# Final output job of the last layer split into two column halves, so that matmul, residual add and store overlap at the kernel's tail

A Trainium2 kernel in raw Bass, reviewed for correctness before it was run.

## The reference

~~~python
import math
import jax, jax.numpy as jnp
from jax import lax
import numpy as np
D_MODEL = 1024
BATCH = 1
SEQ = 512
DEPTH = 2
CHUNK = 64
EPS = 1e-6
ROPE_THETA = 10000.0
A_WIDTH = 512
A_GROUPS = 4
A_GROUP_DIM = A_WIDTH // A_GROUPS
A_BLOCK = 128
B_HEADS = 4
B_HEAD_DIM = 128
B_WIDTH = B_HEADS * B_HEAD_DIM
IDX_HEADS = 8
IDX_DIM = 64
TOPK_MAX = 256
Q_BLOCK = 128
SPLIT_SIZES = (A_WIDTH, A_WIDTH, A_WIDTH,
               B_WIDTH, B_WIDTH, B_WIDTH, B_WIDTH,
               IDX_HEADS * IDX_DIM, IDX_DIM, IDX_HEADS,
               D_MODEL, D_MODEL)
IN_WIDTH = sum(SPLIT_SIZES)
kernel_name = "hybrid_gmlp_dsa_gated_trunk"
def rms_norm(x, g):
    x32 = x.astype(jnp.float32)
    y = x32 * lax.rsqrt(jnp.mean(x32 * x32, axis=-1, keepdims=True) + EPS)
    return (y * g.astype(jnp.float32)).astype(x.dtype)
def layer_norm(x, g, b):
    x32 = x.astype(jnp.float32)
    mu = jnp.mean(x32, axis=-1, keepdims=True)
    xc = x32 - mu
    y = xc * lax.rsqrt(jnp.mean(xc * xc, axis=-1, keepdims=True) + EPS)
    return (y * g.astype(jnp.float32) + b.astype(jnp.float32)).astype(x.dtype)
def rope_tables(s, dim, dtype):
    pos = jnp.arange(s, dtype=jnp.float32)
    inv = ROPE_THETA ** (-jnp.arange(0, dim, 2, dtype=jnp.float32) / dim)
    ang = pos[:, None] * inv[None, :]
    return jnp.cos(ang).astype(dtype), jnp.sin(ang).astype(dtype)
def apply_rope(x, cos, sin):
    x1, x2 = jnp.split(x, 2, axis=-1)
    c = cos[:, None, :]
    s = sin[:, None, :]
    return jnp.concatenate([x1 * c - x2 * s, x1 * s + x2 * c], axis=-1)
def split_columns(proj):
    points = []
    acc = 0
    for size in SPLIT_SIZES[:-1]:
        acc += size
        points.append(acc)
    return jnp.split(proj, points, axis=-1)
def spatial_gating_branch(u, v, z, ws, bs, ln_g, ln_b):
    b, s, _ = u.shape
    v = layer_norm(v, ln_g, ln_b)
    chunk_id = jnp.arange(A_BLOCK) // CHUNK
    mask = chunk_id[None, :] <= chunk_id[:, None]
    w = jnp.where(mask[None], ws, jnp.zeros_like(ws))
    vb = v.reshape(b, s // A_BLOCK, A_BLOCK, A_GROUPS, A_GROUP_DIM)
    mixed = jnp.einsum('gij,bnjgc->bnigc', w, vb) + bs.T[:, :, None]
    return u * mixed.reshape(b, s, A_WIDTH) * jax.nn.silu(z)
def sparse_attention_branch(q, k, v, qi, ki, wi, topk):
    b, s, h, dh = q.shape
    nb = s // Q_BLOCK
    key_chunk = jnp.arange(s) // CHUNK
    ki32 = ki.astype(jnp.float32)
    gather = jax.vmap(lambda arr, ix: arr[ix])
    att_scale = B_HEAD_DIM ** -0.5
    idx_scale = (IDX_DIM ** -0.5) * (IDX_HEADS ** -0.5)
    def block(args):
        n, qb, qib, wib = args
        q_chunk = (n * Q_BLOCK + jnp.arange(Q_BLOCK)) // CHUNK
        admissible = key_chunk[None, :] <= q_chunk[:, None]
        logits = jnp.einsum('bqhd,bsd->bqhs', qib.astype(jnp.float32), ki32)
        score = jnp.einsum('bqh,bqhs->bqs', wib.astype(jnp.float32), jax.nn.relu(logits)) * idx_scale
        score = jnp.where(admissible[None], score, -jnp.inf)
        _, idx = lax.top_k(score, topk)
        valid = key_chunk[idx] <= q_chunk[None, :, None]
        kg = gather(k, idx)
        vg = gather(v, idx)
        att = jnp.einsum('bqhd,bqkhd->bqhk', qb, kg).astype(jnp.float32) * att_scale
        att = jnp.where(valid[:, :, None, :], att, -jnp.inf)
        p = jax.nn.softmax(att, axis=-1).astype(v.dtype)
        return jnp.einsum('bqhk,bqkhd->bqhd', p, vg)
    to_blocks = lambda t: jnp.moveaxis(t.reshape((b, nb, Q_BLOCK) + t.shape[2:]), 1, 0)
    out = lax.map(block, (jnp.arange(nb), to_blocks(q), to_blocks(qi), to_blocks(wi)))
    return jnp.moveaxis(out, 0, 1).reshape(b, s, h * dh)
def setup_inputs(seed: int = 0) -> dict:
    key = jax.random.key(seed)
    ks = jax.random.split(key, 16)
    f32 = jnp.float32
    nrm = lambda k, shape, scale: jax.random.normal(k, shape, f32) * scale
    return {
        "x": jax.random.normal(ks[0], (BATCH, SEQ, D_MODEL), f32),
        "norm_g": 1.0 + nrm(ks[1], (DEPTH, D_MODEL), 0.02),
        "w_in": nrm(ks[2], (DEPTH, D_MODEL, IN_WIDTH), D_MODEL ** -0.5),
        "gate_b": nrm(ks[3], (DEPTH, 2, D_MODEL), 0.02),
        "a_ln_g": 1.0 + nrm(ks[4], (DEPTH, A_WIDTH), 0.02),
        "a_ln_b": nrm(ks[5], (DEPTH, A_WIDTH), 0.02),
        "a_ws": nrm(ks[6], (DEPTH, A_GROUPS, A_BLOCK, A_BLOCK), A_BLOCK ** -0.5),
        "a_bs": 1.0 + nrm(ks[7], (DEPTH, A_GROUPS, A_BLOCK), 0.02),
        "q_norm_g": 1.0 + nrm(ks[8], (DEPTH, B_HEAD_DIM), 0.02),
        "k_norm_g": 1.0 + nrm(ks[9], (DEPTH, B_HEAD_DIM), 0.02),
        "w_oa": nrm(ks[10], (DEPTH, A_WIDTH, D_MODEL), A_WIDTH ** -0.5),
        "w_ob": nrm(ks[11], (DEPTH, B_WIDTH, D_MODEL), B_WIDTH ** -0.5),
        "w_out": nrm(ks[12], (DEPTH, D_MODEL, D_MODEL), D_MODEL ** -0.5),
    }
def reference(x, norm_g, w_in, gate_b, a_ln_g, a_ln_b, a_ws, a_bs, q_norm_g, k_norm_g,
              w_oa, w_ob, w_out):
    b, s, _ = x.shape
    topk = min(TOPK_MAX, s // 4)
    cos_q, sin_q = rope_tables(s, B_HEAD_DIM, x.dtype)
    cos_i, sin_i = rope_tables(s, IDX_DIM, x.dtype)
    for l in range(DEPTH):
        h = rms_norm(x, norm_g[l])
        proj = jnp.einsum('bsd,de->bse', h, w_in[l])
        (a_u, a_v, a_z, b_q, b_k, b_v, b_z, i_q, i_k, i_w, g_a, g_b) = split_columns(proj)
        y_a = spatial_gating_branch(jax.nn.gelu(a_u), jax.nn.gelu(a_v), a_z,
                                    a_ws[l], a_bs[l], a_ln_g[l], a_ln_b[l])
        q = apply_rope(rms_norm(b_q.reshape(b, s, B_HEADS, B_HEAD_DIM), q_norm_g[l]), cos_q, sin_q)
        k = apply_rope(rms_norm(b_k.reshape(b, s, B_HEADS, B_HEAD_DIM), k_norm_g[l]), cos_q, sin_q)
        v = b_v.reshape(b, s, B_HEADS, B_HEAD_DIM)
        qi = apply_rope(i_q.reshape(b, s, IDX_HEADS, IDX_DIM), cos_i, sin_i)
        ki = apply_rope(i_k[:, :, None, :], cos_i, sin_i)[:, :, 0, :]
        att = sparse_attention_branch(q, k, v, qi, ki, i_w, topk)
        y_b = att * jax.nn.silu(b_z)
        o_a = jnp.einsum('bse,ed->bsd', y_a, w_oa[l])
        o_b = jnp.einsum('bse,ed->bsd', y_b, w_ob[l])
        merged = jax.nn.sigmoid(g_a + gate_b[l, 0]) * o_a + jax.nn.sigmoid(g_b + gate_b[l, 1]) * o_b
        x = x + jnp.einsum('bsd,de->bse', merged, w_out[l])
    return x
_drawn_inputs = setup_inputs
def setup_inputs(seed=0):
    import zlib
    import numpy as np
    out = dict(_drawn_inputs(seed))
    spreads = {}
    factors = {'norm_g': 3.473,
     'gate_b': 8.0,
     'a_ln_g': 8.0,
     'a_ln_b': 8.0,
     'a_bs': 8.0,
     'q_norm_g': 8.0,
     'k_norm_g': 8.0}
    for name, (base, spread) in spreads.items():
        noise = np.random.default_rng([zlib.crc32(name.encode()), seed]).standard_normal(out[name].shape)
        drawn = base * np.exp(spread * noise) if base else spread * noise
        out[name] = __import__('jax').numpy.asarray(drawn.astype(out[name].dtype))
    for name, factor in factors.items():
        out[name] = (out[name] * factor).astype(out[name].dtype)
    return out
~~~

## The kernel before

This version passed the check below.

Parts that the change does not touch are left out, as marked.

~~~python
from contextlib import ExitStack
import concourse.bass as bass
import numpy as np
from concourse import mybir
from concourse.alu_op_type import AluOpType as ALU
F32 = mybir.dt.float32
F32R = mybir.dt.float32r
ACT = mybir.ActivationFunctionType
AX = mybir.AxisListType
P = 128
DEPTH, SEQ, D = 2, 512, 1024
CHUNK = 64
EPS = 1e-6
ROPE_THETA = 10000.0
A_WIDTH, A_GROUPS = 512, 4
HEADS, DH = 4, 128
IH, ID = 8, 64
TOPK = min(256, SEQ // 4)
SPLITS = dict(u=A_WIDTH, va=A_WIDTH, za=A_WIDTH, q=HEADS * DH, k=HEADS * DH, vb=HEADS * DH, zb=HEADS * DH,
              iq=IH * ID, ik=ID, iw=IH, ga=D, gb=D)
COL = dict(zip(SPLITS, np.cumsum([0] + list(SPLITS.values())[:-1]).tolist()))
IN_WIDTH = sum(SPLITS.values())
TILES = SEQ // P
ORDER = [1, 0, 3, 2]
assert TOPK >= P
KD = D // P
W512 = 512
SMALL = ID + IH
INDEX = IH * ID + SMALL
ROT_I = (IH + 1) * ID
ATT_SCALE = DH ** -0.5
IDX_SCALE = ID ** -0.5 * IH ** -0.5
FILL = -(2.0 ** 126)
TAKEN = -(2.0 ** 127)
SILU_HALF = 0.5
GROUPS = [
# ... lines 37 to 45 left out
N_PARAMS = 5
TOKEN_MAJOR = {"iq", "k", "q", "vb", "va", "out"}
FIRST_JOB = np.cumsum([0] + [g[3] for g in GROUPS]).tolist()
NJOBS = FIRST_JOB[-1]
NQ = 4
RAW = 4
WARM_UP = 18
GBANKS = 3
SEVEN = 14
UNIT_FIRST = np.cumsum([0] + [SEVEN if g[3] == SEVEN else NQ for g in GROUPS]).tolist()
UNITS = UNIT_FIRST[-1]
PRODUCTS = ["a11", "a12", "s5", "s6", "s3", "s4", "a22"]
W_BLOCK = {"a11": (0, 0), "a12": (1, 0), "s5": (0, 1), "s6": (1, 1), "s3": (1, 1), "s4": (0, 1), "a22": (1, 0)}
W_ADDS = {"s5", "s3", "s4", "a22"}
W_HOME = {"a11": (0, 0), "a12": (0, 1), "s5": (1, 0), "s6": (1, 1), "s3": (0, 0), "s4": (1, 0), "a22": (1, 1)}
SUM_BANK = {"a11": (1, 2), "a12": (7, 3), "s5": (5, 6), "s6": (5, 6), "s3": (1, 2), "s4": (1, 2), "a22": (1, 2)}
OPENS = {"a11", "a12", "s5"}
GOES_TO = {"a11": (0, 0, 1), "a12": (0, 0, 1), "s5": (1, 1, -1), "s6": (0, 1, -1), "s3": (0, 1, -1), "s4": (1, 1, -1),
           "a22": (1, 0, 1)}
HALF_K = KD // 2
OUT_G = len(GROUPS) - 1
GB_G, OA_G, GA_G = OUT_G - 2, OUT_G - 3, OUT_G - 4
OUT_U = UNIT_FIRST[OUT_G]
assert GROUPS[GB_G][0] == "gb" and GROUPS[GA_G][0] == "ga" and SEVEN == 2 * len(PRODUCTS)
SEVENS = (GA_G, GB_G, OUT_G)
GATE_PRODUCTS = ["a11", "a12", "s5", "s3", "s6", "s4", "a22"]
H_ROUNDED = ["s5", "s3", "s6", "s4"]
GATE_HOME = {
    GA_G: {"a11": (0, 0), "a12": (0, 1), "s5": (1, 0), "s6": (1, 1), "s3": (0, 0), "s4": (1, 0), "a22": (0, 1)},
    GB_G: {"a11": (1, 0), "a12": (0, 1), "s5": (0, 0), "s6": (1, 1), "s3": (1, 0), "s4": (0, 0), "a22": (0, 1)}}
GATE_UNITS = dict(scalar=[0, 1, 3, 5], vector=[1, 2, 5, 7])
LATE_GATE_UNITS = dict(scalar=[0, 0, 2, 2, 3, 4, 6, 7, 8, 8], vector=[0, 1, 2, 3, 4, 4, 7, 7, 8, 9])
OB_UNITS = dict(scalar=[9, 9, 10, 11], vector=[10, 10, 11, 12])
LATE_UNITS = dict(scalar=[-1, 0, 1, 1, 4, 5, 6, 7, 9, 9], vector=[-1, 1, 2, 3, 5, 6, 7, 8, 9, 10])
def jobs_of(name):
    return [FIRST_JOB[g] + j for g in range(len(GROUPS)) if GROUPS[g][0] == name for j in range(GROUPS[g][3])]
JOB_IQ, JOB_K, JOB_Q, JOB_VB, JOB_VA, JOB_U, JOB_ZB, JOB_ZA, JOB_GA, JOB_OA, JOB_GB, JOB_OB, JOB_OUT = (
    jobs_of(n) for n in ("iq", "k", "q", "vb", "va", "u", "zb", "za", "ga", "oa", "gb", "ob", "out"))
PLAIN = JOB_OUT[0]
GATE_BANKS = ((0, 2), (1, 6))
OA_BANKS = [2, 6, 0, 1, 2, 0, 1, 6]
OB_BANKS = [2, 0, 1, 2, 0, 1, 2, 0]
JOB_GATES = JOB_GA + JOB_GB
# ... lines 89 to 102 left out
FREED = [0, 1, 2, 6]
BANK_USE = {n: sum(bank_of(m) == bank_of(n) for m in range(n) if takes_bank(m)) for n in range(PLAIN)}
BANK_USES = {b: sum(bank_of(n) == b for n in range(PLAIN) if takes_bank(n)) + (b in (1, 2)) for b in FREED}
GATED = [(d, half) for first, half in ((0, 0), (4, 0), (4, 1), (0, 1)) for d in range(first, first + 4)]
GATE_DONE = {d: max(i + 1 for i, (e, _) in enumerate(GATED) if e == d) for d in range(KD)}
def job_of(name, pos):
    return PLAIN + 2 * PRODUCTS.index(name) + pos
def tiles_of_job(n):
# ... lines 111 to 114 left out
TILE_DONE = {t: max(n - PLAIN + 1 for n in JOB_OUT if tiles_of_job(n)[2] == t) for t in range(TILES)}
assert [TILE_DONE[t] for t in ORDER] == [9, 10, 13, 14]
AFTER_QI = {JOB_IQ[t] + 2: t for t in range(TILES)}
AFTER_K = {JOB_K[t] + 2: t for t in range(TILES)}
AFTER_Q = {JOB_Q[t] + 2: t for t in range(TILES)}
IDX_STEPS = [(b, h) for b in range(1, TILES) for h in range(IH)]
AFTER_IDX = {6 + n // 2: [n - n % 2, n - n % 2 + 1] for n in range(len(IDX_STEPS))}
AFTER_WS = JOB_VA[2]
LN_TILES = {JOB_ZB[0]: [0, 1], JOB_ZB[1]: [2, 3]}
AFTER_MIX = {JOB_ZB[3]: [0, 1], JOB_ZA[0]: [2, 3]}
ATT_STEPS = [(h, b) for b in range(TILES) for h in range(HEADS)]
_slots = JOB_ZA[2:3] + JOB_GA[::2] + JOB_OA[::2] + JOB_GB[0:11:2]
AFTER_ATT = {_slots[i]: i for i in range(len(ATT_STEPS) + 2)}
SPLIT_YB = {JOB_GB[11]: [0, 1], JOB_GB[12]: [2, 3]}
assert min(SPLIT_YB) > max(AFTER_ATT)
X_AFTER = {2: [1], 4: [2], 5: [3]}
ROUNDS = TOPK // 8
H_PARTS = ["-a22 hi to s5", "-a22 lo beside", "a12 hi to s6", "-a11 hi to s3", "-a11 lo beside", "a22 hi to s4"]
H_PARTS_AFTER = {JOB_VB[2]: 0, JOB_VB[3]: 1, JOB_VA[0]: 2, JOB_VA[1]: 3, JOB_VA[3]: 4, JOB_ZA[1]: 5}
H_TERMS = {"s5": 3, "s3": 2, "s6": 2, "s4": 2}
H_SIGN = {"s5": -1.0, "s3": 1.0, "s6": -1.0, "s4": -1.0}
H_HI_AFTER = {JOB_ZA[3]: "s5", JOB_GA[0]: "s3", JOB_GA[2]: "s6", JOB_GA[4]: "s4"}
H_LO_AFTER = {JOB_GA[1]: "s5", JOB_GA[3]: "s3", JOB_GA[5]: "s6", JOB_GA[7]: "s4"}
TOPK_SLOTS = {10: [(1, 1)], 11: [(1, 1)], 12: [(1, 2)], 13: [(1, 2)], 14: [(1, 2)], 15: [(1, 3)], 16: [(1, 3)],
# ... lines 139 to 141 left out
class Signal:
    def __init__(self, ctx, nc, name, per_layer, seeded=True):
        self.sem, self.per = ctx.enter_context(nc.semaphore(name)), per_layer
# ... lines 145 to 147 left out
class Steps:
    def __init__(self, ctx, nc, name):
        self.sem, self.n, self.waited = ctx.enter_context(nc.semaphore(name)), 0, 0
# ... lines 151 to 164 left out
def trunk(nc, x, norm_g, w_in, gate_b, a_ln_g, a_ln_b, a_ws, a_bs, q_norm_g, k_norm_g, w_oa, w_ob, w_out,
          ident, rope_cs, out):
    ctx = ExitStack()
    with ctx:
        def sb(name, shape, dt=F32, keep=ctx):
            return keep.enter_context(nc.sbuf_tensor(name, shape, dt))
# ... lines 171 to 260 left out
        bank = [ctx.enter_context(nc.psum_tensor(f"bank{i}", [P, W512], F32)) for i in range(8)]
        def sig(name, per, seeded=True):
            return Signal(ctx, nc, name, per, seeded)
        s_x0 = [ctx.enter_context(nc.semaphore(f"x_in{t}")) for t in range(TILES)]
        s_small_in = sig("small_weights_in", 16, False)
        s_norm0 = ctx.enter_context(nc.semaphore("first_norm_in"))
        s_norm = ctx.enter_context(nc.semaphore("second_norm_in"))
# ... lines 268 to 270 left out
        s_wraw = [ctx.enter_context(nc.semaphore(f"weights_raw{i}")) for i in range(RAW)]
        s_wadd = [ctx.enter_context(nc.semaphore(f"weights_added{i}")) for i in range(RAW)]
# ... lines 273 to 276 left out
        s_init = ctx.enter_context(nc.semaphore("tiles_initialised"))
        s_zero = ctx.enter_context(nc.semaphore("zero_tile_written"))
# ... lines 279 to 319 left out
        s_hpart = sig("h_part_copied", len(H_PARTS))
        s_hterm = {name: sig(f"h_term_added_{name}", 16 * n, False) for name, n in H_TERMS.items()}
        s_hshi = sig("h_sum_hi_written", 4)
        s_hslo = sig("h_sum_lo_written", 4)
# ... lines 324 to 329 left out
        s_qk = sig("scores", len(ATT_STEPS))
        s_max = sig("score_max", len(ATT_STEPS))
        s_exp = sig("exponentials", len(ATT_STEPS))
        s_rowinv = sig("row_sum_inverse", len(ATT_STEPS))
        s_prob = sig("probs_scaled", len(ATT_STEPS))
        s_pt = sig("probs_transposed", len(ATT_STEPS))
        s_ptc = sig("probs_t_copied", len(ATT_STEPS))
        s_pv = sig("attended", len(ATT_STEPS))
        s_yb = sig("yb_ready", TILES)
        s_ybhi = sig("yb_hi_written", HEADS)
        s_yblo = sig("yb_lo_written", HEADS)
        s_xback = sig("x_reloaded", 16, False)
        s_res = sig("residual_added", len(JOB_OUT))
        s_s5 = sig("s5_pair_made", HALF_K // 2)
        s_s5hi = sig("s5_pair_hi_written", HALF_K // 2)
        s_s5lo = sig("s5_pair_lo_written", HALF_K // 2)
        s_s6 = sig("s6_s3_made", 1)
        s_s4 = sig("s4_made", 1)
        s_shi3 = sig("s6_s3_s4_hi_written", 3)
        s_slo3 = sig("s6_s3_s4_lo_written", 3)
        s_out = ctx.enter_context(nc.semaphore("out_stored"))
        s_stash = sig("x_stashed_tiles_01", 16, False)
        s_stash2 = sig("x_stashed_tiles_23", 16, False)
        s_eye = ctx.enter_context(nc.semaphore("identity_in"))
        vec = Steps(ctx, nc, "vector_steps")
        act_ = Steps(ctx, nc, "scalar_steps")
        poo = Steps(ctx, nc, "gpsimd_steps")
        def seed(engine, *signals):
            for s in signals:
                engine.sem_inc(s.sem, s.per)
        block = ctx.enter_context(nc.Block())
        def block_cols(b):
            at = sum(P * (c + 1) for c in range(1, b))
            return slice(at, at + P * (b + 1))
        def weights(g):
            if g == 0:
                return index_hi[:, :, 0:W512], index_lo[:, :, 0:W512]
            return (w_hi1[:], w_lo1[:]) if g % 2 else (w_hi0[:], w_lo0[:])
        def branch_weights(g, k):
            region, upper = GATE_HOME[g - 1]["s3" if k < 2 else "s6"]
            assert upper == k // 2
            return (w_hi1[:], w_lo1[:]) if region else (w_hi0[:], w_lo0[:])
        def gate_signals(n):
# ... lines 373 to 375 left out
        def slot_free(layer, g):
            if g >= 2:
                return s_job.at(layer, FIRST_JOB[g - 1])
            return s_job.at(layer, (job_of("s3", 1) + 1 if g == 0 else NJOBS) - NJOBS)
        def raw_slot(layer, u):
            return (layer * UNITS + u) % RAW
# ... lines 382 to 442 left out
        SUMS = ["s6", "s3", "s4"]
# ... lines 444 to 457 left out
        def _(sp):
            def x_in(i):
                t = ORDER[i]
                sp.dma_start(x_sb[:, t, :], x[t * P:(t + 1) * P, :]).then_inc(s_x0[i], 16)
            x_in(0)
            for layer in range(DEPTH):
                for u in range(UNITS):
                    g, qt = unit_of(u)
# ... lines 466 to 468 left out
                    if unit_adds(u):
                        continue
                    if layer > 0 or u >= RAW:
                        sp.wait_ge(s_wlo.sem, s_wlo.at(layer, u - RAW + 1))
                    slot = raw_slot(layer, u)
                    if g in SEVENS:
                        part = block_weights(layer, u)
                    else:
                        name, matrix, col, _ = GROUPS[g]
                        src = dict(w_in=w_in, w_oa=w_oa, w_ob=w_ob)[matrix][layer:layer + 1]
                        if matrix in ("w_oa", "w_ob"):
                            part = src[:, qt * P:(qt + 1) * P, :].rearrange("a p (c n) -> (a p) c n", c=2)
                        else:
                            part = src[:, 2 * qt * P:(2 * qt + 2) * P, col:col + W512] \
                                .rearrange("a (k p) n -> p (a k) n", p=P)
                    sp.dma_start(w_raw[:, slot], part).then_inc(s_wraw[slot], 16)
            for name in ("a12", "s3", "s4", "a22"):
                for pos in range(2):
                    n = job_of(name, pos)
                    _, _, t, half, _ = tiles_of_job(n)
                    cols = slice(half * W512, (half + 1) * W512)
                    sp.wait_ge(s_res.sem, s_res.at(DEPTH - 1, n - PLAIN + 1))
                    sp.dma_start(out[t * P:(t + 1) * P, cols], x_sb[:, t, cols]).then_inc(s_out, 16)
            sp.wait_ge(s_out, 16 * 2 * TILES)
        @block.gpsimd
        def _(pool):
            seed(pool, s_xg, s_cos)
            def small_weights(layer):
                pool.dma_start(s_raw[:], w_in[layer:layer + 1, :, COL["ik"]:COL["ik"] + SMALL]
                               .rearrange("a (k p) n -> p (a k) n", p=P)).then_inc(s_small_in.sem, 16)
            for layer in range(DEPTH):
                l = slice(layer, layer + 1)
                if layer == 0:
                    small_weights(0)
                pool.wait_ge(s_xn.sem, s_xn.at(layer, 1))
                pool.dma_start(rope[:], rope_cs).then_inc(s_rope.sem, 16)
                for dst, src in ((kg_bc, k_norm_g), (qg_bc, q_norm_g)):
                    pool.dma_start(dst[:], src[l].to_broadcast([P, dst.shape[1]])).then_inc(s_kq.sem, 16)
                parameters = [
                    (lng_bc, a_ln_g[l].to_broadcast([P, A_WIDTH])),
                    (lnb_bc, a_ln_b[l].to_broadcast([P, A_WIDTH])),
                    (bs_bc, a_bs[l].rearrange("a (g i) -> a g i", g=A_GROUPS).to_broadcast([P, A_GROUPS, P])),
                    (ws_raw, a_ws[l].rearrange("a g i j -> i (a g) j")),
                    (gate_raw, gate_b[l].rearrange("a p c -> (a p) c"))]
                pool.wait_ge(s_xn.sem, s_xn.at(layer, 2))
                pool.wait_ge(s_res.sem, s_res.at(layer, 0))
                for t in range(TILES):
                    pool.wait_ge(s_x0[t], 16)
                stash = out.rearrange("(t p) d -> p t d", p=P)
                pool.dma_start(stash[:, 0:2], x_sb[:, 0:2]).then_inc(s_stash.sem, 16)
                pool.wait_ge(s_kq.sem, s_kq.at(layer, 32))
                pool.wait_ge(s_rope.sem, s_rope.at(layer, 16))
# ... lines 521 to 531 left out
                for n in range(2 * TILES):
# ... lines 533 to 542 left out
                    if n == 0:
                        pool.dma_start(stash[:, 2:4], x_sb[:, 2:4]).then_inc(s_stash2.sem, 16)
                    if n < N_PARAMS:
                        dst, src = parameters[n]
                        pool.dma_start(dst[:], src).then_inc(s_par.sem, 16)
                def add_term(name, n, src):
                    if n > 0:
                        pool.wait_ge(s_hterm[name].sem, s_hterm[name].at(layer, 16 * n))
                    pool.dma_start(h_sum_raw(name), src, accum_op=ALU.add).then_inc(s_hterm[name].sem, 16)
                def part_copied(part):
                    pool.wait_ge(s_hpart.sem, s_hpart.at(layer, H_PARTS.index(part) + 1))
                a21_hi, a21_lo = bottom(h_hi).bitcast(F32), bottom(h_lo).bitcast(F32)
                part_copied("-a22 lo beside")
# ... lines 556 to 581 left out
                pool.wait_ge(s_stash2.sem, s_stash2.at(layer, 16))
                pool.dma_start(x_sb[:], out.rearrange("(t p) d -> p t d", p=P)).then_inc(s_xback.sem, 16)
                if layer + 1 < DEPTH:
                    pool.dma_start(norm_bc[:], norm_g[layer + 1]).then_inc(s_norm, 16)
# ... lines 586 to 593 left out
        def _(pe):
            seed(pe, s_job, s_xt, s_rott, s_idxp, s_wst, s_mix, s_qk, s_pt, s_pv)
            def transpose_x(layer, t):
# ... lines 597 to 599 left out
                for half in range(2):
                    dst = bank[3 + 2 * (t % 2) + half]
                    for k in range(4):
                        kk = 4 * half + k
                        last = nc.tensor.transpose(dst[:, k * P:(k + 1) * P], xn[:, t % 2, kk * P:(kk + 1) * P], eye[:])
                    last.then_inc(s_xt.sem, 1)
            def transpose_rotated(layer, n):
                pe.wait_ge(s_rot.sem, s_rot.at(layer, n + 1))
# ... lines 608 to 616 left out
                if index:
                    last = nc.tensor.transpose(bank[6][:, 0:P], rot[:, IH * ID:IH * ID + 2 * ID], eye[:])
                last.then_inc(s_rott.sem, 1)
            def index_logits(layer, n):
                b, h = IDX_STEPS[n]
# ... lines 622 to 626 left out
                nc.tensor.matmul(dst, q, ki_lo[:, 0:P * (b + 1)], start=True, stop=False)
                nc.tensor.matmul(dst, q, ki_hi[:, 0:P * (b + 1)], start=False, stop=True).then_inc(s_idxp.sem, 1)
            def transpose_ws(layer):
                pe.wait_ge(s_par.sem, s_par.at(layer, 16 * N_PARAMS))
                pe.wait_ge(s_rotc.sem, s_rotc.at(layer, 3 * TILES))
                for g in range(A_GROUPS):
                    last = nc.tensor.transpose(bank[5][:, g * P:(g + 1) * P], ws_raw[:, g], eye[:])
                last.then_inc(s_wst.sem, 1)
            def mix(layer, g):
                if g == 0:
# ... lines 637 to 640 left out
                for n in range(TILES):
                    last = nc.tensor.matmul(bank[3 + g][:, n * P:(n + 1) * P], v_a[:, n, g * P:(g + 1) * P],
                                            ws_t[:, g], start=True, stop=True)
                last.then_inc(s_mix.sem, 1)
            def attend(layer, i):
                if i >= 2:
# ... lines 647 to 650 left out
                    for c in range(b + 1):
                        last = nc.tensor.matmul(bank[7][:, h * P:(h + 1) * P], v_b[:, c, h * DH:(h + 1) * DH],
                                                probs_t[:, c * P:(c + 1) * P], start=(c == 0), stop=(c == b))
                    last.then_inc(s_pv.sem, 1)
                if 1 <= i <= len(ATT_STEPS):
                    h, b = ATT_STEPS[i - 1]
# ... lines 657 to 659 left out
                    for c in range(b + 1):
                        last = nc.tensor.transpose(bank[5][:, c * P:(c + 1) * P],
                                                   probs[:, (i - 1) % 2, c * P:(c + 1) * P], eye[:])
                    last.then_inc(s_pt.sem, 1)
                if i < len(ATT_STEPS):
                    h, b = ATT_STEPS[i]
                    if i == 0:
                        pe.wait_ge(s_um.sem, s_um.at(layer, A_GROUPS))
                    if i >= 2:
                        pe.wait_ge(s_max.sem, s_max.at(layer, i - 1))
                    nc.tensor.matmul(bank[3 + i % 2][:, 0:P * (b + 1)], q_t[:, h, b * P:(b + 1) * P],
                                     k_t[:, h, 0:P * (b + 1)], start=True, stop=True).then_inc(s_qk.sem, 1)
            def three_pass(dst, pairs, ready=None):
                for n, (s_h, s_l, m_h, m_l) in enumerate(pairs):
                    if ready:
                        ready(n)
                    nc.tensor.matmul(dst, s_h, m_l, start=(n == 0), stop=False)
                    nc.tensor.matmul(dst, s_l, m_h, start=False, stop=False)
                    last = nc.tensor.matmul(dst, s_h, m_h, start=False, stop=(n == len(pairs) - 1))
                return last
            def out_job(layer, n):
                name, pos, t, half, _ = tiles_of_job(n)
                dst = bank[SUM_BANK[name][pos]]
                tok = slice((1 - pos) * P, (2 - pos) * P)
                if name == "a11":
                    b = SUM_BANK[name][pos]
                    pe.wait_ge(s_free[b].sem, s_free[b].at(layer, BANK_USES[b] - 1))
                elif name == "a12":
                    pe.wait_ge(s_yb.sem, s_yb.at(layer, TILES))
                elif name == "s5":
                    if pos == 1:
                        pe.wait_ge(s_free[6].sem, s_free[6].at(layer, BANK_USES[6]))
                else:
                    before = dict(s6="s5", s3="a11", s4="s3", a22="s4")[name]
                    pe.wait_ge(s_res.sem, s_res.at(layer, job_of(before, pos) - PLAIN + 1))
                (w_hi, w_lo), w_k = block_home(OUT_G, name)
                a_hi, a_lo = left_operand(name)
                for k in range(HALF_K):
                    if pos == 0 and k % 2 == 0:
                        pe.wait_ge(s_wlo.sem, s_wlo.at(layer, OUT_U + 2 * PRODUCTS.index(name) + k // 2 + 1))
                    if name == "a11":
                        pe.wait_ge(s_mlo.sem, s_mlo.at(layer, k // 2 + 1))
                    elif name == "a12":
                        pe.wait_ge(s_mlo.sem, s_mlo.at(layer, (HALF_K + k) // 2 + 1))
                    elif name == "s5":
                        pe.wait_ge(s_s5lo.sem, s_s5lo.at(layer, k // 2 + 1))
                    elif name == "a22":
                        pe.wait_ge(s_blo.sem, s_blo.at(layer, 1))
                    elif name in SUMS and k == 0:
                        pe.wait_ge(s_slo3.sem, s_slo3.at(layer, SUMS.index(name) + 1))
                    wk, first = w_k.start + k, k == 0 and name in OPENS
                    nc.tensor.matmul(dst[:], a_hi[:, k, tok], w_lo[:, wk], start=first, stop=False, skip_group_check=True)
                    nc.tensor.matmul(dst[:], a_lo[:, k, tok], w_hi[:, wk], start=False, stop=False, skip_group_check=True)
                    last = nc.tensor.matmul(dst[:], a_hi[:, k, tok], w_hi[:, wk], start=False, stop=(k == HALF_K - 1),
                                            skip_group_check=True)
                last.then_inc(s_job.sem, 1)
            def gate_job_products(layer, g, n):
                name, p = gate_of_job(n)
                _, s_snap, s_add, _, _ = gate_signals(n)
# ... lines 719 to 727 left out
                else:
                    pe.wait_ge(s_add.sem, s_add.at(layer, 4 + p + 1))
                if p == 0 and g == GA_G and name in H_ROUNDED:
                    pe.wait_ge(s_hslo.sem, s_hslo.at(layer, H_ROUNDED.index(name) + 1))
                (w_hi, w_lo), w_k = block_home(g, name)
                a_hi, a_lo = gate_operand(name)
                for k in range(HALF_K):
# ... lines 735 to 737 left out
                    for i in range(2):
# ... lines 739 to 741 left out
                        last = nc.tensor.matmul(dst, w_hi[:, wk, col], a_hi[:, k], start=False, stop=(k == HALF_K - 1),
                                                skip_group_check=True)
                last.then_inc(s_job.sem, 1)
            def job(layer, g, j):
                name = GROUPS[g][0]
# ... lines 747 to 776 left out
                last = three_pass(dst[:], pairs, ready)
                last.then_inc(s_job.sem, 1)
            def index_job(layer, t):
                tok, half = slice(ORDER[t] * P, (ORDER[t] + 1) * P), INDEX // 2
# ... lines 781 to 786 left out
                if ORDER[t] == 0:
                    for k in range(KD):
# ... lines 789 to 792 left out
                        last = products(bank[t % GBANKS], IH * ID, k, SMALL)
                    last.then_inc(s_job.sem, 1)
                    return
                for ks in ((range(0, 4), range(4, 6), range(6, 8)) if t == 0 else (range(KD),)):
# ... lines 797 to 807 left out
                    for k in ks:
                        if t == 2 and k == KD // 2:
                            transpose_rotated(layer, 0)
                        last = products(bank[7], half, k)
                last.then_inc(s_job.sem, 1)
            pe.wait_ge(s_zero, 1)
            for _ in range(WARM_UP):
# ... lines 815 to 846 left out
        def _(act):
# ... lines 848 to 852 left out
            def rounded(layer, u):
                (hi, _), free = home(layer, u)
                sem, value = landed(layer, u)
                act.wait_ge(sem, value)
                act.wait_ge(s_job.sem, free)
                nc.scalar.activation(hi, w_raw[:, raw_slot(layer, u)], ACT.Copy).then_inc(s_whi.sem, 1)
            def merged_hi(layer, pair):
# ... lines 860 to 870 left out
            def sum_rounded(layer, name):
                if name == "s6":
                    act.wait_ge(s_s6.sem, s_s6.at(layer, 1))
                    act.wait_ge(s_job.sem, s_job.at(layer, JOB_OB[-1] + 1))
                if name == "s4":
                    act.wait_ge(s_s4.sem, s_s4.at(layer, 1))
# ... lines 877 to 887 left out
            def gate_copied(layer, n):
                name, p = gate_of_job(n)
                gate, s_snap, _, _, _ = gate_signals(n)
                act.wait_ge(s_job.sem, s_job.at(layer, n + 1))
                if n == JOB_GA[0]:
                    act.wait_ge(s_mix.sem, s_mix.at(layer, A_GROUPS))
# ... lines 894 to 899 left out
            def gate_tanh(layer, g, name, p):
# ... lines 901 to 903 left out
                if name == "a22":
                    act.wait_ge(s_job.sem, s_job.at(layer, n + 1))
                else:
                    act.wait_ge(s_add.sem, s_add.at(layer, dict(a12=0, s6=2, s4=4)[name] + p + 1))
# ... lines 908 to 937 left out
            def h_sum_rounded(layer, name):
                act.wait_ge(s_hterm[name].sem, s_hterm[name].at(layer, 16 * H_TERMS[name]))
                if name == "s5":
                    act.wait_ge(s_job.sem, s_job.at(layer, JOB_ZA[-1] + 1))
                    act.wait_ge(s_hterm["s3"].sem, s_hterm["s3"].at(layer, 32))
                if name == "s3":
# ... lines 944 to 951 left out
            def h_part_copied(layer, i):
# ... lines 953 to 957 left out
                dst, src, sign = [(h_sum_raw("s5"), f(bottom(h_hi, upper)), -1.0), (h_beside[:], f(bottom(h_lo, upper)), -1.0),
                                  (h_sum_raw("s6"), f(top(h_hi, upper)), 1.0), (h_sum_raw("s3"), f(top(h_hi)), -1.0),
                                  (h_beside[:], f(top(h_lo)), -1.0), (h_sum_raw("s4"), f(bottom(h_hi, upper)), 1.0)][i]
                nc.scalar.activation(dst, src, ACT.Copy, scale=sign).then_inc(s_hpart.sem, 1)
            def evacuate(layer, n):
                if n in JOB_OA + JOB_OB + JOB_OUT:
# ... lines 964 to 968 left out
                if n == JOB_ZB[0]:
                    act.wait_ge(s_lnv.sem, s_lnv.at(layer, 1))
                    root(layer, ln_std[:], mv[:, :, 1]).then_inc(s_lnstd.sem, 1)
                    nc.scalar.preload_act_table(ACT.Tanh)
                act.wait_ge(s_job.sem, s_job.at(layer, n + 1))
                if n in JOB_IQ:
                    t = n - JOB_IQ[0]
# ... lines 976 to 1036 left out
            def beside(layer, n):
# ... lines 1038 to 1082 left out
                if n in JOB_OB:
                    d = n - JOB_OB[0]
                    if d == 0:
                        act.wait_ge(s_job.sem, s_job.at(layer, JOB_GB[-1] + 1))
                    if d == KD - 1:
                        s5_rounded(layer, 0)
# ... lines 1089 to 1101 left out
            def x_std(layer, t):
                c = 2 * TILES * HEADS + t
                act.wait_ge(s_res.sem, s_res.at(layer, TILE_DONE[ORDER[t]] - len(JOB_OUT)))
                act.wait_ge(s_x0[t], 16)
                if t == 0:
# ... lines 1107 to 1110 left out
            def h_rounded(layer, t, halves=range(2)):
                used = job_of("s3", 1) if ORDER[t] < TILES // 2 else JOB_OUT[-1]
                act.wait_ge(s_job.sem, s_job.at(layer, used + 1 - NJOBS))
                for half in halves:
                    act.wait_ge(s_xt.sem, s_xt.at(layer, 2 * t + half + 1))
# ... lines 1116 to 1118 left out
            def small_rounded(layer):
                act.wait_ge(s_small_in.sem, s_small_in.at(layer, 16))
                act.wait_ge(s_job.sem, slot_free(layer, 0))
                nc.scalar.activation(index_hi[:, :, W512:INDEX], s_raw[:], ACT.Copy).then_inc(s_shi.sem, 1)
            act.wait_ge(s_init, 1)
            x_std(0, 0)
# ... lines 1125 to 1165 left out
        def _(dve):
# ... lines 1167 to 1258 left out
            def merged_lo(layer, pair):
                k = slice(2 * pair, 2 * pair + 2)
                dve.wait_ge(s_mhi.sem, s_mhi.at(layer, pair + 1))
                nc.vector.scalar_tensor_tensor(top(h_lo, k), top(g_b, k), 0.5, top(h_hi, k).bitcast(F32),
                                               ALU.mult, ALU.subtract).then_inc(s_mlo.sem, 1)
            def bottom_lo(layer):
                k = slice(HALF_K, KD)
                dve.wait_ge(s_bhi.sem, s_bhi.at(layer, 1))
                nc.vector.scalar_tensor_tensor(bottom(h_lo, k), bottom(g_b, k), 0.5, bottom(h_hi, k).bitcast(F32),
                                               ALU.mult, ALU.subtract).then_inc(s_blo.sem, 1)
            def s4_sum(layer):
                dve.wait_ge(s_s6.sem, s_s6.at(layer, 1))
                dve.wait_ge(s_s5lo.sem, s_s5lo.at(layer, HALF_K // 2))
                nc.vector.tensor_tensor(s5_s4_raw, top(g_b), bottom(g_b), ALU.subtract).then_inc(s_s4.sem, 1)
            def s5_sum(layer, pair):
                k, d = (slice(first + 2 * pair, first + 2 * pair + 2) for first in (0, HALF_K))
# ... lines 1275 to 1284 left out
            def s5_remainder(layer, pair):
                k = slice(2 * pair, 2 * pair + 2)
                dve.wait_ge(s_s5hi.sem, s_s5hi.at(layer, pair + 1))
                nc.vector.scalar_tensor_tensor(bottom(h_lo, k), s5_s4_raw[:, k], 0.5, bottom(h_hi, k).bitcast(F32),
                                               ALU.mult, ALU.subtract).then_inc(s_s5lo.sem, 1)
            def sum_remainder(layer, name):
                hi, lo = left_operand(name)
                dve.wait_ge(s_shi3.sem, s_shi3.at(layer, SUMS.index(name) + 1))
                nc.vector.scalar_tensor_tensor(lo, raw_sum(name), -0.5 if name == "s3" else 0.5, hi.bitcast(F32),
                                               ALU.mult, ALU.subtract).then_inc(s_slo3.sem, 1)
            def h_sum_remainder(layer, name):
                hi, lo = gate_operand(name)
                dve.wait_ge(s_hshi.sem, s_hshi.at(layer, H_ROUNDED.index(name) + 1))
                nc.vector.scalar_tensor_tensor(lo, h_sum_raw(name), H_SIGN[name], hi.bitcast(F32),
                                               ALU.mult, ALU.subtract).then_inc(s_hslo.sem, 1)
            def gate_added(layer, n):
                name, p = gate_of_job(n)
# ... lines 1302 to 1305 left out
                part = dict(a12=top(gate, gate_tiles(0, p)), s6=top(gate, gate_tiles(1, p)),
                            s4=bottom(gate, gate_tiles(1, p)))[name]
                dve.wait_ge(s_job.sem, s_job.at(layer, n + 1))
                dve.wait_ge(s_snap.sem, s_snap.at(layer, dict(a12=0, s6=4, s4=2)[name] + p + 1))
                vec.link(dve, nc.vector.tensor_tensor(part, part, bank[b][:].rearrange("p (i q) -> p i q", i=2), ALU.add))
# ... lines 1311 to 1313 left out
            def evacuate(layer, n):
# ... lines 1315 to 1343 left out
                elif n in JOB_ZA:
                    c = n - JOB_ZA[0]
                    dve.wait_ge(s_tanh.sem, s_tanh.at(layer, 4 + c + 1))
                    vec.link(dve, nc.vector.scalar_tensor_tensor(silu_z, t_half[:, c % 2], 1.0, src[:],
                                                                 ALU.add, ALU.mult))
                    dve.sem_inc(free.sem, 1)
                    dve.sem_inc(s_zused.sem, 1)
# ... lines 1351 to 1353 left out
                elif n in JOB_OA:
                    d = n - JOB_OA[0]
                    dve.wait_ge(s_job.sem, s_job.at(layer, n + 1))
                    dve.wait_ge(s_ga.sem, s_ga.at(layer, GATE_DONE[d]))
                    vec.link(dve, nc.vector.scalar_tensor_tensor(g_a[:, d], g_a[:, d], 1.0, src[:], ALU.add, ALU.mult))
                    dve.sem_inc(free.sem, 1)
                    dve.sem_inc(s_ma.sem, 1)
                elif n in JOB_OB:
                    d = n - JOB_OB[0]
                    dve.wait_ge(s_job.sem, s_job.at(layer, n + 1))
                    dve.wait_ge(s_gb.sem, s_gb.at(layer, GATE_DONE[d]))
                    vec.link(dve, nc.vector.scalar_tensor_tensor(g_b[:, d], g_b[:, d], 1.0, src[:], ALU.add, ALU.mult))
                    dve.sem_inc(free.sem, 1)
                    nc.vector.tensor_tensor(g_b[:, d], g_b[:, d], g_a[:, d], ALU.add).then_inc(s_sum.sem, 1)
                    if d >= 2 and d % 2 == 0:
                        merged_lo(layer, d // 2 - 1)
                    if d == KD - 2:
                        s5_sum(layer, 0)
                    if d == KD - 1:
                        s5_sum(layer, 1)
                        remainder(layer, OUT_U + 4)
                        merged_lo(layer, KD // 2 - 1)
                elif n in JOB_OUT:
                    name, pos, t, half, sign = tiles_of_job(n)
                    dve.wait_ge(s_job.sem, s_job.at(layer, n + 1))
                    if n == PLAIN:
                        dve.wait_ge(s_xback.sem, s_xback.at(layer, 16))
                    part = x_sb[:, t, half * W512:(half + 1) * W512]
                    b = SUM_BANK[name][pos]
                    if n - PLAIN >= 2:
                        dve.wait_ge(s_res.sem, s_res.at(layer, n - PLAIN - 1))
                    nc.vector.tensor_tensor(part, part, bank[b][:], ALU.add if sign > 0 else ALU.subtract) \
                        .then_inc(s_res.sem, 1)
                    if name == "a22":
                        dve.wait_ge(s_res.sem, s_res.at(layer, n - PLAIN + 1))
                        dve.sem_inc(s_free[b].sem, 1)
            def ln_apply(layer, t):
                tile = v_a[:, t]
                vec.link(dve, nc.vector.tensor_scalar(tile, tile, mv[:, t, 0:1], ln_rstd[:, t:t + 1],
                                                      ALU.subtract, ALU.mult))
                vec.link(dve, nc.vector.tensor_tensor(tile, tile, lng_bc[:], ALU.mult))
                nc.vector.tensor_tensor(tile, tile, lnb_bc[:], ALU.add).then_inc(s_ln.sem, 1)
            def layer_norm(layer, n):
                if n == min(LN_TILES):
                    dve.wait_ge(s_par.sem, s_par.at(layer, 16 * N_PARAMS))
                    dve.wait_ge(s_lnstd.sem, s_lnstd.at(layer, 1))
                    vec.link(dve, nc.vector.reciprocal(ln_rstd[:], ln_std[:]))
                for t in LN_TILES.get(n, []):
                    ln_apply(layer, t)
            def beside(layer, n):
# ... lines 1404 to 1458 left out
            def small_remainder(layer):
                dve.wait_ge(s_shi.sem, s_shi.at(layer, 1))
                nc.vector.tensor_tensor(index_lo[:, :, W512:INDEX], s_raw[:], index_hi[:, :, W512:INDEX].bitcast(F32),
                                        ALU.subtract).then_inc(s_slo.sem, 1)
            first_tile(0)
            for layer in range(DEPTH):
# ... lines 1465 to 1534 left out
def kernel(x, norm_g, w_in, gate_b, a_ln_g, a_ln_b, a_ws, a_bs, q_norm_g, k_norm_g, w_oa, w_ob, w_out):
# ... lines 1536 to 1545 left out
    aps = {k: nc.dram_tensor(f"in_{k}", v.shape, F32, kind="ExternalInput").ap() for k, v in arrays.items()}
    out = nc.dram_tensor("out", (SEQ, D), F32, kind="ExternalOutput").ap()
# ... lines 1548 to 1551 left out
~~~

## The change

The last of the fourteen output jobs ends the kernel, and its matmuls, residual add and store ran strictly one after the other. In the last layer this job is now computed as two groups of 256 columns. The vector engine adds the first half to the residual, and the sync engine stores it, while the tensor engine is still computing the second half. Two new semaphores carry the first half's progress, and the second half keeps the existing `s_job` and `s_res` counts.

~~~diff
--- before.py
+++ after.py
@@ -347,8 +347,10 @@
         s_s4 = sig("s4_made", 1)
         s_shi3 = sig("s6_s3_s4_hi_written", 3)
         s_slo3 = sig("s6_s3_s4_lo_written", 3)
         s_out = ctx.enter_context(nc.semaphore("out_stored"))
+        s_side = ctx.enter_context(nc.semaphore("last_job_first_columns"))
+        s_side_added = ctx.enter_context(nc.semaphore("last_job_first_columns_added"))
         s_stash = sig("x_stashed_tiles_01", 16, False)
         s_stash2 = sig("x_stashed_tiles_23", 16, False)
         s_eye = ctx.enter_context(nc.semaphore("identity_in"))
         vec = Steps(ctx, nc, "vector_steps")
@@ -486,11 +488,16 @@
                 for pos in range(2):
                     n = job_of(name, pos)
                     _, _, t, half, _ = tiles_of_job(n)
                     cols = slice(half * W512, (half + 1) * W512)
+                    if n == JOB_OUT[-1]:
+                        cols, rest = slice(half * W512, half * W512 + W512 // 2), slice(half * W512 + W512 // 2, (half + 1) * W512)
+                        sp.wait_ge(s_side_added, 1)
+                        sp.dma_start(out[t * P:(t + 1) * P, cols], x_sb[:, t, cols]).then_inc(s_out, 16)
+                        cols = rest
                     sp.wait_ge(s_res.sem, s_res.at(DEPTH - 1, n - PLAIN + 1))
                     sp.dma_start(out[t * P:(t + 1) * P, cols], x_sb[:, t, cols]).then_inc(s_out, 16)
-            sp.wait_ge(s_out, 16 * 2 * TILES)
+            sp.wait_ge(s_out, 16 * (2 * TILES + 1))
         @block.gpsimd
         def _(pool):
             seed(pool, s_xg, s_cos)
             def small_weights(layer):
@@ -693,8 +700,19 @@
                     before = dict(s6="s5", s3="a11", s4="s3", a22="s4")[name]
                     pe.wait_ge(s_res.sem, s_res.at(layer, job_of(before, pos) - PLAIN + 1))
                 (w_hi, w_lo), w_k = block_home(OUT_G, name)
                 a_hi, a_lo = left_operand(name)
+                if layer == DEPTH - 1 and n == JOB_OUT[-1]:
+                    for side in range(2):
+                        cols = slice(side * W512 // 2, (side + 1) * W512 // 2)
+                        for k in range(HALF_K):
+                            wk = w_k.start + k
+                            nc.tensor.matmul(dst[:, cols], a_hi[:, k, tok], w_lo[:, wk, cols], start=False, stop=False, skip_group_check=True)
+                            nc.tensor.matmul(dst[:, cols], a_lo[:, k, tok], w_hi[:, wk, cols], start=False, stop=False, skip_group_check=True)
+                            last = nc.tensor.matmul(dst[:, cols], a_hi[:, k, tok], w_hi[:, wk, cols], start=False,
+                                                    stop=(k == HALF_K - 1), skip_group_check=True)
+                        last.then_inc(s_side if side == 0 else s_job.sem, 1)
+                    return
                 for k in range(HALF_K):
                     if pos == 0 and k % 2 == 0:
                         pe.wait_ge(s_wlo.sem, s_wlo.at(layer, OUT_U + 2 * PRODUCTS.index(name) + k // 2 + 1))
                     if name == "a11":
@@ -1374,13 +1392,25 @@
                         remainder(layer, OUT_U + 4)
                         merged_lo(layer, KD // 2 - 1)
                 elif n in JOB_OUT:
                     name, pos, t, half, sign = tiles_of_job(n)
+                    part = x_sb[:, t, half * W512:(half + 1) * W512]
+                    b = SUM_BANK[name][pos]
+                    if layer == DEPTH - 1 and n == JOB_OUT[-1]:
+                        dve.wait_ge(s_res.sem, s_res.at(layer, n - PLAIN - 1))
+                        for side in range(2):
+                            cols = slice(side * W512 // 2, (side + 1) * W512 // 2)
+                            if side == 0:
+                                dve.wait_ge(s_side, 1)
+                            else:
+                                dve.wait_ge(s_job.sem, s_job.at(layer, n + 1))
+                            nc.vector.tensor_tensor(part[:, cols], part[:, cols], bank[b][:, cols],
+                                                    ALU.add if sign > 0 else ALU.subtract) \
+                                .then_inc(s_side_added if side == 0 else s_res.sem, 1)
+                        return
                     dve.wait_ge(s_job.sem, s_job.at(layer, n + 1))
                     if n == PLAIN:
                         dve.wait_ge(s_xback.sem, s_xback.at(layer, 16))
-                    part = x_sb[:, t, half * W512:(half + 1) * W512]
-                    b = SUM_BANK[name][pos]
                     if n - PLAIN >= 2:
                         dve.wait_ge(s_res.sem, s_res.at(layer, n - PLAIN - 1))
                     nc.vector.tensor_tensor(part, part, bank[b][:], ALU.add if sign > 0 else ALU.subtract) \
                         .then_inc(s_res.sem, 1)
~~~

## The check

The check is the build for the chip, then a run in the instruction-level simulator with its race detector on. The run must end, and the outputs must be finite and agree with the reference within bounds. The ways it can end:

A. it passes
B. a data race: two accesses to the same memory (SBUF, PSUM or DRAM) that nothing orders, a PSUM bank conflict among them
C. a semaphore race: a wait that different increments can meet, or an increment or clear that is not ordered with a wait and can change what the wait sees
D. deadlock or hang: instructions wait on each other for ever, whether the build finds the cycle, the simulator stops, or the run times out
E. NaN or inf turns up in an output or on the way
F. wrong values: finite, but they differ from the reference by more than the check allows
G. a read of memory that was never written or still holds another tile's data, or an access out of bounds
H. the build refuses the kernel: no space, an operand or instruction that the hardware rules do not allow, or a check of the builder such as low-precision accumulation
I. the chip stops the program with an error

## The review, before the run

**Least trusted: bank 2 during the second half.** `JOB_OUT[-1]` is product `a22`, position 1, and `SUM_BANK["a22"]` is `(1, 2)`, so `dst` and `bank[b]` are both bank 2. Its 512 fp32 columns are exactly one 2 KiB bank, so both halves lie in it, on all 128 partitions.

PE closes side 0 with `last.then_inc(s_side if side == 0 else s_job.sem, 1)` and goes straight on to twelve matmuls (four k, three passes) into `dst[:, 256:512]`. It does not wait for DVE between the sides.

DVE needs only `dve.wait_ge(s_side, 1)` before its `tensor_tensor` reads `bank[b][:, 0:256]`. `s_side` orders this read after the side 0 matmuls. Nothing orders it against the side 1 matmuls: PE never waits on `s_side_added`, and DVE waits for `s_job` only before side 1.

The bytes are disjoint, but the bank and all four quadrants are shared. The Trainium skill's PSUM page says that a TensorE write and a VectorE read of one bank and quadrant collide even at disjoint columns. It tells kernels to guard by bank and quadrant rather than by address.

The overlap is also certain in time. Side 1 streams at least 12 × 256 columns, over 1.2 µs at 2.4 GHz, and the DVE read falls inside that. The old code had no such pair, because DVE waited for `s_job.at(layer, n + 1)`, after PE's last write to the bank.

**Bank 2 before the split: safe.** PE still executes the wait on `s_res` for `s4` at the same position, so the previous DVE read of the bank is finished.

**Accumulation: safe.** `a22` is not in `OPENS`, so the old code also used `start=False` throughout. Bank 2's bits were set over all columns by `a11`, `s3` and `s4`. Each half adds the same twelve products per element in the same order.

**Skipped PE waits: safe.** The new branch returns before the `s_blo` wait. PE passed that wait in `a22` position 0, and the `s_wlo` waits apply only to position 0. PE's program order carries both.

**`s_job` and `s_res`: safe.** Each still gets one increment for this job, from side 1. Side 0 uses `s_side` and `s_side_added`, each incremented once under `layer == DEPTH - 1` and awaited at 1.

**Skipped `s_free` increment: safe.** The DVE return omits `dve.sem_inc(s_free[b].sem, 1)` only in the last layer. Its consumer is the following layer, which does not exist.

**Residual tile: safe.** `GOES_TO["a22"]` is `(1, 0, 1)`, and no other product targets that block, so this part is updated once. DVE waited for `s_xback` at `PLAIN`. The two adds touch disjoint columns.

**Stores: safe.** SP waits for `s_side_added` before storing columns 0:256 and for the full `s_res` count before the rest. While the first DMA reads, DVE writes other columns. There are eight original stores plus one, so `16 * (2 * TILES + 1)` = 144 is exact.

**Shapes: safe.** `side * W512 // 2` gives 0:256 and 256:512. `w_lo[:, wk, cols]`, `part[:, cols]` and `bank[b][:, cols]` agree in width.

**Deadlock:** no cycle. PE waits for nothing new, DVE waits for PE, and SP waits for DVE.

**Build:** two more semaphores are needed, and the visible declarations do not suggest exhaustion.

The remaining doubt is whether the race detector works by bank or only by byte. By byte, every pair above is ordered or disjoint and the version passes.

A 0.27, B 0.63, C 0.02, D 0.02, E 0.01, F 0.01, G 0.01, H 0.02, I 0.01

Forecast: B

## The result

The version failed with a data race.

~~~text
PsumBankConflict: PSUM bank conflict (core 0): DVE READ(bank2) and the earlier PE WRITE(bank2) both use PSUM bank 2, partitions 0-31, and nothing orders them: the earlier instruction is PE instruction #4262 and engine DVE is only synchronized with PE instructions through #4250. Two engines may not access one 2048-byte PSUM bank within the same 32-partition quadrant at the same time, reads included and whether or not their bytes overlap (here partitions 0-127 on PE and 0-127 on DVE): the bank is one single-ported RAM per partition and the hardware does not arbitrate. On trn2 the NEFF runs to completion and NRT reports TRAINIUM_NC_ERROR_TYPE_PSUM_COLLISION (NRT_EXEC_COMPLETED_WITH_ERR, code 1004), a colliding read can return corrupted data and a colliding Activation or DVE write is mostly dropped; measured for every pairing of a PE write, an Activation read or write and a DVE read or write in one block, clean across quadrants and across banks. Order the two with a semaphore wait, or put them on different banks. (neuron-cc's scheduler fences such pairs, in a pass concourse does not run; Tile serializes the accesses to each PSUM bank.)
Prior Instruction I-5633 :  PE Matmult out=[dt.float32@bank2_set+256:[[512, 128], [1, 256]]] in=[dt.float32r@w_hi1_set+3840:[[4096, 128], [1, 256]], dt.float32r@h_hi_set+3840:[[4096, 128], [1, 128]]] start_tensor_calc=False stop_tensor_calc=True tile_size=(128, 128) tile_position=(0, 0)  update:S[job_done]++1
Current Instruction I-9857 : DVE TensorTensor wait:S[last_job_first_columns]>=1 out=[dt.float32@x_sb_set+2048:[[4096, 128], [1, 256]]] in=[dt.float32@x_sb_set+2048:[[4096, 128], [1, 256]], dt.float32@bank2_set:[[512, 128], [1, 256]]] op=AluOpType.add  update:S[last_job_first_columns_added]++1
~~~

## The repair

A later version passed the same check. Against the failing version:

~~~diff
--- before.py
+++ after.py
@@ -54,18 +54,19 @@
 SEVEN = 14
 UNIT_FIRST = np.cumsum([0] + [SEVEN if g[3] == SEVEN else NQ for g in GROUPS]).tolist()
 UNITS = UNIT_FIRST[-1]
 PRODUCTS = ["a11", "a12", "s5", "s6", "s3", "s4", "a22"]
 W_BLOCK = {"a11": (0, 0), "a12": (1, 0), "s5": (0, 1), "s6": (1, 1), "s3": (1, 1), "s4": (0, 1), "a22": (1, 0)}
 W_ADDS = {"s5", "s3", "s4", "a22"}
 W_HOME = {"a11": (0, 0), "a12": (0, 1), "s5": (1, 0), "s6": (1, 1), "s3": (0, 0), "s4": (1, 0), "a22": (1, 1)}
 SUM_BANK = {"a11": (1, 2), "a12": (7, 3), "s5": (5, 6), "s6": (5, 6), "s3": (1, 2), "s4": (1, 2), "a22": (1, 2)}
 OPENS = {"a11", "a12", "s5"}
+LAST_BANK = SUM_BANK["s6"][1]
 GOES_TO = {"a11": (0, 0, 1), "a12": (0, 0, 1), "s5": (1, 1, -1), "s6": (0, 1, -1), "s3": (0, 1, -1), "s4": (1, 1, -1),
            "a22": (1, 0, 1)}
 HALF_K = KD // 2
 OUT_G = len(GROUPS) - 1
 GB_G, OA_G, GA_G = OUT_G - 2, OUT_G - 3, OUT_G - 4
 OUT_U = UNIT_FIRST[OUT_G]
 assert GROUPS[GB_G][0] == "gb" and GROUPS[GA_G][0] == "ga" and SEVEN == 2 * len(PRODUCTS)
 SEVENS = (GA_G, GB_G, OUT_G)
 GATE_PRODUCTS = ["a11", "a12", "s5", "s3", "s6", "s4", "a22"]
@@ -698,23 +699,24 @@
                         pe.wait_ge(s_free[6].sem, s_free[6].at(layer, BANK_USES[6]))
                 else:
                     before = dict(s6="s5", s3="a11", s4="s3", a22="s4")[name]
                     pe.wait_ge(s_res.sem, s_res.at(layer, job_of(before, pos) - PLAIN + 1))
                 (w_hi, w_lo), w_k = block_home(OUT_G, name)
                 a_hi, a_lo = left_operand(name)
                 if layer == DEPTH - 1 and n == JOB_OUT[-1]:
                     for side in range(2):
                         cols = slice(side * W512 // 2, (side + 1) * W512 // 2)
+                        part = (dst, bank[LAST_BANK])[side][:, cols]
                         for k in range(HALF_K):
                             wk = w_k.start + k
-                            nc.tensor.matmul(dst[:, cols], a_hi[:, k, tok], w_lo[:, wk, cols], start=False, stop=False, skip_group_check=True)
-                            nc.tensor.matmul(dst[:, cols], a_lo[:, k, tok], w_hi[:, wk, cols], start=False, stop=False, skip_group_check=True)
-                            last = nc.tensor.matmul(dst[:, cols], a_hi[:, k, tok], w_hi[:, wk, cols], start=False,
+                            nc.tensor.matmul(part, a_hi[:, k, tok], w_lo[:, wk, cols], start=side == 1 and k == 0, stop=False, skip_group_check=True)
+                            nc.tensor.matmul(part, a_lo[:, k, tok], w_hi[:, wk, cols], start=False, stop=False, skip_group_check=True)
+                            last = nc.tensor.matmul(part, a_hi[:, k, tok], w_hi[:, wk, cols], start=False,
                                                     stop=(k == HALF_K - 1), skip_group_check=True)
                         last.then_inc(s_side if side == 0 else s_job.sem, 1)
                     return
                 for k in range(HALF_K):
                     if pos == 0 and k % 2 == 0:
                         pe.wait_ge(s_wlo.sem, s_wlo.at(layer, OUT_U + 2 * PRODUCTS.index(name) + k // 2 + 1))
                     if name == "a11":
                         pe.wait_ge(s_mlo.sem, s_mlo.at(layer, k // 2 + 1))
                     elif name == "a12":
@@ -1392,24 +1394,25 @@
                         remainder(layer, OUT_U + 4)
                         merged_lo(layer, KD // 2 - 1)
                 elif n in JOB_OUT:
                     name, pos, t, half, sign = tiles_of_job(n)
                     part = x_sb[:, t, half * W512:(half + 1) * W512]
                     b = SUM_BANK[name][pos]
                     if layer == DEPTH - 1 and n == JOB_OUT[-1]:
                         dve.wait_ge(s_res.sem, s_res.at(layer, n - PLAIN - 1))
                         for side in range(2):
-                            cols = slice(side * W512 // 2, (side + 1) * W512 // 2)
+                            cols = (slice(0, W512), slice(W512 // 2, W512))[side]
                             if side == 0:
                                 dve.wait_ge(s_side, 1)
                             else:
                                 dve.wait_ge(s_job.sem, s_job.at(layer, n + 1))
-                            nc.vector.tensor_tensor(part[:, cols], part[:, cols], bank[b][:, cols],
+                                dve.wait_ge(s_side_added, 1)
+                            nc.vector.tensor_tensor(part[:, cols], part[:, cols], bank[(b, LAST_BANK)[side]][:, cols],
                                                     ALU.add if sign > 0 else ALU.subtract) \
                                 .then_inc(s_side_added if side == 0 else s_res.sem, 1)
                         return
                     dve.wait_ge(s_job.sem, s_job.at(layer, n + 1))
                     if n == PLAIN:
                         dve.wait_ge(s_xback.sem, s_xback.at(layer, 16))
                     if n - PLAIN >= 2:
                         dve.wait_ge(s_res.sem, s_res.at(layer, n - PLAIN - 1))
                     nc.vector.tensor_tensor(part, part, bank[b][:], ALU.add if sign > 0 else ALU.subtract) \
~~~

## Which parts matter

Each of these was run through the same check:

- only the part of the repair at lines 63 to 63 (from `GOES_TO = {"a11": (0, 0, 1), "a12": (0, 0, 1), "s5": (1, 1, -1), "s6":`) of the failing version: failed with a data race, as before
- only the part of the repair at lines 1401 to 1401 (from `cols = slice(side * W512 // 2, (side + 1) * W512 // 2)`) of the failing version: failed with a data race, as before
- the repair without its part at lines 707 to 711 (from `for k in range(HALF_K):`) of the failing version: failed with a data race, as before
- the repair without its part at lines 1401 to 1401 (from `cols = slice(side * W512 // 2, (side + 1) * W512 // 2)`) of the failing version: gave wrong values ("output 0 (1, 512, 1024): relative error 2.565e-01 (under 2e-2 is asked for); farthest at (0, 352, 263): -304.763427734375 for 30.10395050048828")
- the repair without its part at lines 1406 to 1406 (from `nc.vector.tensor_tensor(part[:, cols], part[:, cols], bank[b][:, cols]`) of the failing version: failed with a data race ("RaceCondition: Single-core race (core 0) / READ(x_sb) without proper synchronization with prior op WRITE(x_sb) which is DVE instruction #954, but this READ is only synchronized with DVE instructions through #953. / Prior Instruction I-9857 : DVE TensorTensor wait:S[last_job_first_columns]>=1 out=[dt.float32@x_sb_set+2048:[[4096, 128], [1, 512]]] in=[dt.float32@x_sb_set+2048:[[4096, 128], [1, 512]], dt.float32@bank2_set:[[512, 128], [1, 512]]] op=AluOpType.add  update:S[last_job_first_columns_added]++1")

## Why

**The fault.** The last output job of the last layer is `a22`, position 1. `SUM_BANK["a22"]` is `(1, 2)`, so both of its column halves lie in bank 2. PE writes columns 0:256 and signals with `last.then_inc(s_side if side == 0 else s_job.sem, 1)`. It then goes straight on to columns 256:512 of the same `dst`.

DVE passes `dve.wait_ge(s_side, 1)` and reads `bank[b][:, cols]`, columns 0:256 of bank 2. That wait orders the read after side 0 only. PE never waits for the read, and within this job DVE waits for `s_job` only before side 1. The twelve matmuls of side 1 are therefore unordered with the read.

The message gives the same count. DVE is synchronised through PE #4250, and the conflicting write is #4262, a distance of 12. One side is `HALF_K` = 4 steps of three passes, also 12. The printed matmul writes `bank2_set+256`, has `stop_tensor_calc=True` and updates `job_done`, so it is the last matmul of side 1. That #4250 is the last matmul of side 0 is an inference from this distance. The bytes are disjoint, but the tool judges by bank and 32-partition quadrant.

**The repair.** `LAST_BANK = SUM_BANK["s6"][1]` is bank 6. With `part = (dst, bank[LAST_BANK])[side][:, cols]`, side 1 goes to bank 6 while DVE reads bank 2. This cures the fault, because in the overlap the two engines use different banks. Without the part at 707 to 711 the race returned as before.

Bank 6 is free by then. The wait that PE already makes is for `s4`, position 1, an `s_res` count of 12 within the layer. The last add from bank 6, `s6` at position 1, is count 8.

The remaining lines keep the result right after the move:

- `start=side == 1 and k == 0` opens a fresh sum in bank 6, which still holds the sums of `s5` and `s6`.
- Columns 256:512 of bank 2 still hold the sums of `a11`, `s3` and `s4`. DVE must add them too, so side 0 now covers `slice(0, W512)`. Without that line the run gave wrong values, farthest at row 352, column 263, which lies in tile 2 and in the second column half.
- Side 1 now reads `x_sb` columns that side 0 has just written, hence `dve.wait_ge(s_side_added, 1)`. Without the part at 1406 the detector reported exactly this read-after-write on `x_sb`. That part also holds the choice of bank 6 for the DVE read, and no run separates the two.

The constant alone and the widened columns alone each left the race as it was. They serve the repair but do not remove the conflict.

**Not settled.** The message shows missing order, not that the two accesses coincided. A smaller repair would keep bank 2 and make PE wait for `s_side_added` before side 1 (not run). It would give up the overlap of the first add with the second half's matmuls.

## On a chip

It can do harm on a chip if the two accesses coincide. The Trainium skill's PSUM page reports that a TensorE write and a VectorE read in one bank and quadrant raised `PSUM_COLLISION` on every execute measured, disjoint columns included, and that colliding reads mostly returned wrong data. Side 1 streams 12 × 256 columns, about 1.3 µs at one column per cycle and 2.4 GHz, right after the signal that releases the read, so a collision is likely, but no chip run of this kernel is shown.

## The review in hindsight

The review named the fault, the bank and the letter. The deciding step was to take the two halves as one 2 KiB bank and ask what holds PE back: "PE never waits on `s_side_added`, and DVE waits for `s_job` only before side 1."

There are two real flaws. "The overlap is also certain in time" rests on the length of side 1 alone. The latency of the signal and the moment when DVE starts were not worked out, and the tool message proves only a missing order. The step was not needed, because missing order is enough for the detector.

The review also left 0.27 on a pass, on the doubt whether the detector works by byte. The page it had cited states the chip's rule by bank and quadrant, the check lists a PSUM bank conflict under B, and the tool text judges in the same way: "whether or not their bytes overlap".

## What to carry to other kernels

When a job is split so that one engine drains the first part while PE computes the second, check that the two parts lie in different PSUM banks or different 32-partition quadrants. Disjoint columns of one bank are not enough. A signal from producer to consumer orders only the work before it, so look for what holds back the producer's next writes. If the second part moves to another bank, account for any partial sum left in the old bank, and order two adds by the vector engine to the same columns with a wait or an explicit drain.
